# A change to a kernel

A Trainium2 kernel in raw Bass. Each change is traced through the code before it is run; then its result is given, and at the end why.

## The inputs

From the reference program:

~~~python
D_MODEL = 2048
BATCH = 1
SEQ = 256
DEPTH = 2
PLE_DIM = 256
ROPE_THETA = 10000.0
NORM_EPS = 1e-6
Q_BLOCK = 128
NEG = -1e30
FORCE = 1e6
GLA_HEADS = 8
GLA_DK = 64
GLA_DV = 128
GLA_GATE_RANK = 16
GLA_TAU = 16.0
GLA_CHUNK = 64
MLA_HEADS = 8
MLA_Q_RANK = 512
MLA_KV_RANK = 512
MLA_NOPE = 128
MLA_ROPE = 64
MLA_V = 128
NSA_HEADS = 16
NSA_KV_GROUPS = 4
NSA_HPG = NSA_HEADS // NSA_KV_GROUPS
NSA_HEAD_DIM = 128
NSA_CMP_LEN = 32
NSA_CMP_STRIDE = 16
NSA_SEL_LEN = 64
NSA_SEL_TOPK = 16
NSA_WINDOW = 512
NSA_SEL_QCHUNK = 32
FFN_HIDDEN = -(-8 * D_MODEL // (3 * 256)) * 256
AB_SPLITS = (GLA_HEADS * GLA_DK, GLA_HEADS * GLA_DK, GLA_HEADS * GLA_DV, GLA_HEADS * GLA_DV,
             GLA_GATE_RANK, MLA_Q_RANK, MLA_KV_RANK, MLA_ROPE)
AB_IN = sum(AB_SPLITS)
AB_MIX = GLA_HEADS * GLA_DV + MLA_HEADS * MLA_V
NSA_KV_W = NSA_KV_GROUPS * NSA_HEAD_DIM
NSA_SPLITS = (NSA_HEADS * NSA_HEAD_DIM,) + (NSA_KV_W,) * 6 + (3 * NSA_HEADS,)
NSA_IN = sum(NSA_SPLITS)
~~~

The reference program's inputs, by name, type and shape:

~~~text
x: float32 [1, 256, 2048]
p: float32 [2, 1, 256, 256]
positions: int32 [1, 256]
ln_mix_pre: float32 [2, 2048]
ln_mix_post: float32 [2, 2048]
ln_ffn_pre: float32 [2, 2048]
ln_ffn_post: float32 [2, 2048]
ab_w_in: float32 [1, 2048, 4176]
gla_w_alpha_up: float32 [1, 16, 512]
gla_b_alpha: float32 [1, 512]
gla_norm_w: float32 [1, 128]
mla_q_norm_w: float32 [1, 512]
mla_w_uq: float32 [1, 512, 1536]
mla_kv_norm_w: float32 [1, 512]
mla_w_ukv: float32 [1, 512, 2048]
ab_w_out: float32 [1, 2048, 2048]
nsa_w_in: float32 [1, 2048, 5168]
nsa_b_gate: float32 [1, 48]
nsa_cmp_pos: float32 [1, 2, 32, 128]
nsa_cmp_w1: float32 [1, 2, 4096, 128]
nsa_cmp_w2: float32 [1, 2, 128, 128]
nsa_w_out: float32 [1, 2048, 2048]
ffn_w_gate: float32 [2, 2048, 5632]
ffn_w_up: float32 [2, 2048, 5632]
ffn_w_down: float32 [2, 5632, 2048]
ple_w_gate: float32 [2, 2048, 2048]
ple_b_gate: float32 [2, 2048]
ple_w_proj: float32 [2, 256, 2048]
~~~

## The kernel

This version passes the check below. Parts that the changes do not touch are left out, as marked.

~~~python
from contextlib import ExitStack
import numpy as np
import concourse.bass as bass
from concourse import mybir
from concourse.alu_op_type import AluOpType as ALU
F32 = mybir.dt.float32
F32R = mybir.dt.float32r
U32 = mybir.dt.uint32
I32 = mybir.dt.int32
ACT = mybir.ActivationFunctionType
AX = mybir.AxisListType
P = 128
# ... lines 13 to 21 left out
CMP_LEN, CMP_STRIDE, NCMP = 32, 16, 15
MLA_SCALE = float((128 + 64) ** -0.5)
NSA_SCALE = float(128 ** -0.5)
GELU_C = float(2.0 * np.sqrt(2.0 / np.pi))
# ... lines 26 to 29 left out
MAGIC = 12582912.0
PI_IN = 3.1415925
ZC0, ZC1, ZC2, QG, UQN, UQR, UKK, UKV, KG, VG, GG, OUT0 = 0, 1, 2, 3, 4, 6, 7, 9, 11, 12, 14, 16
FFN0 = OUT0 + 6
# ... lines 34 to 40 stand in the diff
GATE = tuple(f + FFN_SLOTS + 2 for f in FFNS)
NSLOTS = GATE[1] + 4
W_GT = 48
W_ZC = 1104 // 3
# ... lines 45 to 59 left out
def nsa_plan():
    plan, t = {}, 0
    for g in range(3):
        for j in range(4):
# ... lines 64 to 67 left out
            plan[(SQ + 1 + g, j)] = ops
    plan[(SQ + 3, 3)] += [("st", t)]
    plan[(OUT1, 0)] = [("qt", 3), ("st", t + 1)]
    plan[(OUT1, 1)] = [("cs", 3), ("st", t + 2)]
    for k, gap in enumerate(((OUT1, 2), (OUT1, 3), (OUT1, 3), (OUT1 + 1, 0), (OUT1 + 1, 1), (OUT1 + 1, 1))):
# ... lines 73 to 75 left out
NSA_AT = nsa_plan()
PP_AT = {(OUT0, 2): 0, (OUT1 + 1, 2): 1}
OUT_UNITS = ((0, 0), (0, 1), (1, 0), (1, 1), (0, 2), (1, 2), (0, 3), (1, 3))
CP_STEP = {0: 0, 4: 1, 8: 2, 12: 3}
# ... lines 80 to 86 stand in the diff
def staged(prompt):
    plan = {}
    for slots in (range(QG, OUT0 + 1), range(L1, OUT1 + 2)):
        run = [(s, j) for s in slots for j in range(units(s))]
# ... lines 91 to 95 left out
STAGED_DVE = staged((QG, GG, GG + 1, OUT0) + tuple(range(SQ + 1, OUT1 + 2)))
def evac_stage(s):
    return None if s in (0, L1, OUT1 + 1) else 0 if QG < s <= KG else 1
class Ring:
# ... lines 100 to 107 left out
    def place(self, s, j):
        return (BASE[s] + j if isinstance(s, int) else j - self.less) % 4
# ... lines 110 to 115 left out
        self.eng, self.sem, self.n, self.i, self.per, self.base = eng, sem, 0, None, 0, 0
# ... lines 117 to 126 left out
def build(nc, T):
# ... lines 128 to 131 left out
    nsa_in, nsa_out = rows(T["nsa_w_in"][0]), rows(T["nsa_w_out"][0])
    wg, wu, wd, plg, plp = ([rows(T[n][i]) for i in range(2)] for n in (
        "ffn_w_gate", "ffn_w_up", "ffn_w_down", "ple_w_gate", "ple_w_proj"))
    w1_d = T["nsa_cmp_w1"]
# ... lines 136 to 139 left out
    with ctx:
# ... lines 141 to 146 left out
        def sem(name):
            return ctx.enter_context(nc.semaphore(name))
# ... lines 149 to 152 left out
        BL = nc.alloc_sbuf_tensor_at("BL", [P, 2, CMP_LEN, 2, 60], F32R, offset=xa0)
        raw = sb("raw", [P, 4, 2048])
        whl = sb("whl", [P, 2, 2, 2048], F32R)
        wh, wl = whl[:, 0, :, :], whl[:, 1, :, :]
        ident = sb("ident", [P, P])
# ... lines 158 to 175 left out
        GE = sb("GE", [P, 2, 4, 32])
# ... lines 177 to 184 left out
        def zt(name, off, shape, dt=F32):
            assert off + int(np.prod(shape[1:])) * 4 <= ZS, name
            return nc.alloc_sbuf_tensor_at(name, shape, dt, offset=z0 + off)
# ... lines 188 to 196 left out
        KrZ = zt("KrZ", 49792, [P, 2, SEQ])
        loga, kinv, E1 = zt("loga", 24576, [P, NT, 512]), zt("kinv", 28672, [P, NT, 512]), zt("E1", 32768, [P, NT, 512])
        qdT, kiT = zt("qdT", 36864, [P, 4, SEQ]), zt("kiT", 40960, [P, 4, SEQ])
        SS, oT = zt("SS", 45056, [P, 4, 3, P]), zt("oT", 51200, [P, 512])
        AT = [zt("ATa", 24576, [P, 2, 512]), zt("ATb", 32768, [P, 2, 512])]
        zq, KB = zt("zq", 0, [P, 2, NT, 512]), zt("KB", 8192, [P, 2, NT, 512])
        PT1 = zt("PT1", 11264, [P, 2, 384])
        SP1 = [zt("SP1a", 8192, [P, 2, 384]), zt("SP1b", 40960, [P, 2, 384])]
        vs, vw = zt("vs", 16384, [P, NT, 512]), zt("vw", 20480, [P, NT, 512])
        kcT, vcT = zt("kcT", 24576, [P, 4, SEQ]), zt("vcT", 28672, [P, 4, SEQ])
        ksT, kwT = zt("ksT", 32768, [P, 4, SEQ]), zt("kwT", 36864, [P, 4, SEQ])
# ... lines 208 to 214 stand in the diff
        PXh, PXl = zt("PXh", 51200, [P, 2, SEQ], F32R), zt("PXl", 53248, [P, 2, SEQ], F32R)
        XA, XB, PX = (XAh, XAl), (XBh, XBl), (PXh, PXl)
        XIN, XMID = (XA, XB), (XB, XA)
        PG = ctx.enter_context(nc.psum_tensor("PG", [P, 2, NT, 512], F32))
        MB = ctx.enter_context(nc.psum_tensor("MB", [P, 4, 512], F32))
# ... lines 220 to 224 left out
        unit_done, half_done = sem("unit_done"), sem("half_done")
        evac_a, evac_v = sem("evac_a"), sem("evac_v")
# ... lines 227 to 247 left out
        gb_ps, ge_a, ge_v = sem("gb_ps"), sem("ge_a"), sem("ge_v")
        gt_ps, gt_sb, gu_ps, gd_sb, gs_ok = (sem(n) for n in ("gt_ps", "gt_sb", "gu_ps", "gd_sb", "gs_ok"))
        at_zero, at_ps, at_ok, go_ps, go_sq, go_ok = (sem(n) for n in (
# ... lines 251 to 257 stand in the diff
        qe_ok, qt_ps, qt_sb = sem("qe_ok"), sem("qt_ps"), sem("qt_sb")
        cs_ps, cs_in, cs_e, cs_ok, cp_ps, pct_sb = (sem(n) for n in (
            "cs_ps", "cs_in", "cs_e", "cs_ok", "cp_ps", "pct_sb"))
        N_VIN, N_START, N_CONST = 8, 2, 6
        COPY0 = {QG: (qg, 0), KG: (kg, 0), UKV: (Vm, 0), UKV + 1: (Vm, 512), VG: (vg, 0), VG + 1: (vg, 512),
                 SVS: (vs, 0), SVW: (vw, 0)}
        block = ctx.enter_context(nc.Block())
        def shape_of(s):
            return 4, 512 if not isinstance(s, int) else W_ZC if s <= ZC2 else W_VG if s in (SVW, SGT) else 512
        def width(s):
            return shape_of(s)[0] * shape_of(s)[1]
        @block.sync
        def _(sp):
# ... lines 271 to 279 left out
            U = Ring()
            def unit(s, j, src, kc, ncol):
                if not (isinstance(s, int) and U(s) + j < 4):
                    sp.wait_ge(lo_ready, U(s) + (j - 3))
                place = U.place(s, j)
                dst = raw[:, place, 0:kc * ncol].rearrange("p (c n) -> p c n", c=kc)
                sp.dma_start(dst, src).then_inc(raw_in[place], 16)
# ... lines 287 to 307 left out
            for layer in range(2):
# ... lines 309 to 328 left out
                for i in (2, 3):
                    unit(PROJ[layer][i], 0, plp[layer][:, 0:2, 512 * i:512 * i + 512], 2, 512)
                U.loop(GATE[layer])
                with sp.Fori(0, 4) as i:
                    k_units(i + GATE[layer], plg[layer], i * 512)
# ... lines 334 to 342 stand in the diff
                            k_units(s, nsa_in, 2048 + 512 * kv[s], shape_of(s)[1])
                    U.loop(SQ)
                    with sp.Fori(0, 4) as i:
                        k_units(i + SQ, nsa_in, i * 512)
# ... lines 347 to 354 left out
        def _(pool):
# ... lines 356 to 381 left out
            for k, name in enumerate(POW):
# ... lines 383 to 393 left out
                if name == "mix1":
                    pool.wait_ge(bt_ok, 2)
                    pool.memset(VB[:, :, :, :], 0.0).then_inc(vb_zero, 1)
        @block.tensor
        def _(pe):
            mm = nc.tensor.matmul
            pstep = Steps(pe, pe_step)
            U = Ring()
# ... lines 402 to 410 left out
            def unit(s, j, X, kc=4, ncol=512, need=None, par=None, pos=None, banks=None, fine=False, mid=None, half=False):
                pe.wait_ge(hi_ready, U(s) + (j + 1))
                par = s % 2 if par is None else par
                pos = j if pos is None else pos
                bank = (lambda m: PG[:, par, m, 0:ncol]) if banks is None else banks
                k = U.place(s, j) % 2
                def product(x, w, c, m):
                    chunk = max(pos, 0) * kc + c
                    return mm(bank(m), X[x][:, chunk, m * P:(m + 1) * P], w[:, k, c * ncol:(c + 1) * ncol],
                              start=x == 0 and w is wh and c == 0 and pos in (0, -1),
                              stop=w is wl and c == kc - 1 and pos in (3, -1))
                for c in range(kc):
                    if need is not None and (c == 0 or fine and c == 2):
                        pe.wait_ge(tx_hi, need - 1 + c // 2 if fine else need)
                    for m in range(NT):
                        last = product(0, wh, c, m)
                if mid and mid[0] == 1:
                    mid[1]()
                if need is not None:
                    pe.wait_ge(tx_lo, need)
                if half:
                    pe.wait_ge(lo_ready, U(s) + (j + 1))
                    for m in range(NT):
                        for x, w in ((1, wh), (0, wl)):
                            for c in range(kc):
                                last = product(x, w, c, m)
                        if m == 0:
                            last.then_inc(half_done, 1)
                else:
                    for x, w in ((1, wh), (0, wl)):
                        if w is wl:
                            pe.wait_ge(lo_ready, U(s) + (j + 1))
                        for c in range(kc):
                            for m in range(NT):
                                last = product(x, w, c, m)
                        if x == 1 and mid and mid[0] == 2:
                            mid[1]()
                last.then_inc(unit_done, 1)
            def unit_t(s, X, x0):
# ... lines 450 to 460 left out
                last.then_inc(unit_done, 1)
            def banks_free(s):
                if isinstance(s, int) and s < 2:
                    return
                pe.wait_ge(evac_a, s - 1)
                pe.wait_ge(evac_v, s - 1)
# ... lines 467 to 628 left out
            def gap(s, j):
# ... lines 630 to 645 left out
                if (s, j) in MLA_AT:
                    t = MLA_AT[(s, j)]
                    if t == 0:
                        pe.wait_ge(qrt_sb, 1)
                        pe.wait_ge(evac_a, UKK + 2)
                        pe.wait_ge(evac_v, UKK + 2)
                    if t == 2:
                        pe.wait_ge(evac_a, UKV + 2)
                        pe.wait_ge(evac_v, UKV + 2)
# ... lines 655 to 666 left out
                if (s, j) in KT_AT:
                    k = KT_AT[(s, j)]
                    pe.wait_ge(ke_ok, k + 1)
                    if k == 1:
                        pe.wait_ge(evac_a, SVC + 1)
                    if k:
# ... lines 673 to 685 stand in the diff
                        for jj in range(4):
                            last = mm(MB[32 * jj:32 * jj + 32, 1, g * P:(g + 1) * P], GE[:, 1, g, :], w2s[:, 1, :],
                                      start=True, stop=True)
                    last.then_inc(c2_ps, 1)
                for op, g in NSA_AT.get((s, j), ()):
                    nsa_op(op, g)
            def nsa_guard(s):
                g = s - (SQ + 2)
# ... lines 694 to 699 left out
            nc.tensor.transpose(MB[:, 2, P:P + 64], vin2[:, :], ident[0:64, 0:64]).then_inc(vt_ps, 1)
# ... lines 701 to 718 left out
            def crossing(pr, X, q, ready, need=None):
# ... lines 720 to 722 left out
                def ready_and_free(b, m):
                    if b in (2, 3):
                        pe.wait_ge(evac_a, pr + 1)
# ... lines 726 to 746 left out
            for layer in range(2):
# ... lines 748 to 757 left out
                else:
                    for n, (panel, part) in enumerate(OUT_UNITS):
# ... lines 760 to 762 left out
                        pe.wait_ge(head_ok, 4 * part + 4)
# ... lines 764 to 772 left out
                for g, n in enumerate(GROUPS):
                    b = ffn_base(layer, g)
                    q0 = TQ[f"hid{layer}"] + 2 * sum(GROUPS[:g])
                    def hid_in(p):
                        pe.wait_ge(evac_v, p * 2 + (b + 2))
# ... lines 778 to 814 left out
                for s in range(GATE[0] + 1, L1 + 1):
                    banks_free(s)
                    for j in range(4):
                        if s < L1:
                            unit(s, j, XIN[0])
                        else:
                            unit(s, j, XIN[1], need=q + 2 * j + 2)
                        if j == 1:
                            fresh_in(q, s - GATE[0] - 1, panel_here)
                for s in range(L1 + 1, OUT1):
# ... lines 825 to 843 stand in the diff
            A = nc.scalar.activation
            step = Steps(act, act_step)
            U = Ring()
            def flat(t):
                return t.rearrange("p a t -> p (a t)")
            def split(s, j, w=None):
                w = w or width(s)
                place = U.place(s, j)
                act.wait_ge(raw_in[place], U.landed(s, j))
                if not (isinstance(s, int) and U(s) + j < 2):
                    act.wait_ge(unit_done, U(s) + (j - 1))
                A(wh[:, place % 2, 0:w], raw[:, place, 0:w], ACT.Copy).then_inc(hi_ready, 1)
            def split_in(X, n, q, c0, col=None, b0=0, banks=2):
                for b in range(b0, b0 + n):
                    act.wait_ge(tx_ps, q + (b + 1))
                    src = MB[:, b % banks, :]
                    if col is None:
                        A(flat(X[:, bass.ds(c0 + 2 * b, 2), :]), src, ACT.Copy).then_inc(tx_hi, 1)
                    else:
                        for c in range(2):
                            k = 2 * b + c
                            last = A(X[:, c0 + k, :], src[:, c * SEQ:(c + 1) * SEQ], ACT.Copy,
                                     scale=vcol[:, col + k:col + k + 1])
# ... lines 867 to 881 left out
            def scaled(dst, src, k):
                A(dst, src, ACT.Copy, scale=rsd[:, k, 0:1]).then_inc(evac_a, 1)
# ... lines 884 to 891 left out
            def mla_stage(t):
                if 1 <= t <= MLA_STEPS:
                    act.wait_ge(pt_done, t)
                    A(PT0[:, :, :], MB[:, 2:4, 0:384], ACT.Copy).then_inc(pt_sb, 1)
# ... lines 896 to 903 left out
            def nsa_stage(t):
                if t >= 2:
                    act.wait_ge(pv_done, MLA_STEPS + t - 1)
                    A(XMID[1][0][:, t - 2, :], MB[:, 2, 0:SEQ], ACT.Copy).then_inc(o_hi, 1)
                if t in CP_STEP:
                    g = CP_STEP[t]
                    act.wait_ge(cp_ps, g + 1)
                    A(PcT[:, g % 2, :], MB[:, 3, 0:SEQ], ACT.Copy).then_inc(pct_sb, 1)
                if t < NSA_STEPS:
                    exps(MLA_STEPS + t, SP1[t % 2])
                if 1 <= t <= NSA_STEPS:
                    act.wait_ge(pt_done, MLA_STEPS + t)
                    A(PT1[:, :, :], MB[:, 2:4, 0:384], ACT.Copy).then_inc(pt_sb, 1)
            def gla_stage(k):
                if k == 0:
                    act.wait_ge(ga_ps, 1)
                    A(loga[:, :, :], MB[:, 2:4, :], ACT.Copy).then_inc(ga_t, 1)
# ... lines 921 to 923 left out
                if k == 1:
                    act.wait_ge(gb_ps, 1)
                    A(E1[:, :, :], MB[:, 0:2, :], ACT.Exp).then_inc(ge_a, 1)
                    A(kinv[:, :, :], MB[:, 0:2, :], ACT.Exp, scale=-1.0).then_inc(ge_a, 1)
                    A(rt[:, :, :], MB[:, 2:4, :], ACT.Exp).then_inc(ge_a, 1)
                if k == 2:
                    act.wait_ge(gt_ps, 1)
                    A(flat(qdT[:, :, :]), flat(MB[:, 0:2, :]), ACT.Copy)
                    A(flat(kiT[:, :, :]), flat(MB[:, 2:4, :]), ACT.Copy).then_inc(gt_sb, 1)
                if k == 3:
                    act.wait_ge(gu_ps, 1)
                    A(flat(decs[:, :, :]), MB[:, 0, 384:400], ACT.Exp).then_inc(gd_sb, 1)
# ... lines 936 to 940 left out
            def evac(s):
                act.wait_ge(unit_done, U.end(s))
# ... lines 943 to 947 left out
                elif s in (UQN, UQN + 1, UKK, UKK + 1):
                    t, c = (QnT, 4 * (s - UQN)) if s < UKK else (KnT, 4 * (s - UKK))
                    A(flat(t[:, c:c + 2, :]), src, ACT.Copy).then_inc(evac_a, 1)
                elif s in (GG, GG + 1):
                    act.wait_ge(ge_v, 1)
                    if s == GG + 1:
                        act.wait_ge(evac_v, GG + 1)
                    act.wait_ge(rs_ok, 1)
                    for m in range(NT):
                        last = A(rt[:, m, :], PG[:, s % 2, m, :], ACT.Tanh, scale=rsh[:, 0, m:m + 1])
                    last.then_inc(evac_a, 1)
                elif s in COPY0:
                    t, c = COPY0[s]
                    w = shape_of(s)[1]
                    if s in (UKV, UKV + 1):
                        A(t[:, 0, c:c + w], src[:, 0:w], ACT.Copy).then_inc(evac_a, 1)
                    else:
                        scaled(t[:, 0, c:c + w], src[:, 0:w], 0 if s < L1 else 2)
# ... lines 966 to 975 stand in the diff
                    act.drain().then_inc(evac_a, 1)
                else:
                    act.drain().then_inc(evac_a, 1)
            def at_gap(k):
                if k == (QG, 2):
# ... lines 981 to 984 left out
                    A(AL[0:16, :], MB[0:16, 2, 0:SEQ], ACT.Copy).then_inc(al_sb, 1)
                if k == (UQR + 2, 0):
# ... lines 987 to 990 left out
                    A(KrZ[64:P, 1, :], MB[64:P, 1, 0:SEQ], ACT.Copy).then_inc(qrt_sb, 1)
# ... lines 992 to 1000 left out
                if k in PP_AT:
                    split_in(PXh, 1, TQ[f"p{PP_AT[k]}"], 0)
                if k in KT_AT:
# ... lines 1004 to 1010 stand in the diff
                    if op == "qt":
                        act.wait_ge(qt_ps, g + 1)
                        A(flat(QT[:, g % 2, :, :]), flat(PG[:, (SQ + g) % 2, :, :]), ACT.Copy).then_inc(qt_sb, 1)
# ... lines 1014 to 1018 left out
                if k == (OUT1 + 1, 1):
# ... lines 1020 to 1022 left out
            def stage(s, j):
                if j == evac_stage(s):
                    evac(s - 1)
                if (s, j) == (ZC1, 1):
                    act.wait_ge(ang_ok, 1)
                    A(sinT[:, :, :], ang[:, :, :], ACT.Sin)
# ... lines 1029 to 1038 stand in the diff
                    (vin[48:64, :], T["ln_ffn_pre"][1].rearrange("(c k) -> c k", k=P)),
                    (vin[64:68, :], T["mla_q_norm_w"][0].rearrange("(c k) -> c k", k=P)),
                    (vin[68:72, :], T["mla_kv_norm_w"][0].rearrange("(c k) -> c k", k=P)),
                    (vin2[0:32, :], T["nsa_cmp_pos"][0, 0]),
# ... lines 1043 to 1047 left out
            A(vcol[:, :], MB[:, 2, 0:72], ACT.Copy).then_inc(vt_sb, 1)
            A(posT[:, :], MB[:, 2, P:P + 64], ACT.Copy).then_inc(vt_sb, 1)
# ... lines 1050 to 1059 left out
            for layer in range(2):
                s0 = OUTS[layer]
                def mixer_panel(i, done=None):
                    s = i + s0
                    act.wait_ge(unit_done, done or U.end(s))
                    A(rt[:, 0, :], PG[:, s % 2, 0, :], ACT.Square, accum_out=ss[:, 0, bass.ds(i, 1)]).then_inc(sq_done, 1)
                    act.wait_ge(mul_done, i + (4 * layer + 1))
                    A(rt[:, 1, :], PG[:, s % 2, 1, :], ACT.Square, accum_out=ss[:, 1, bass.ds(i, 1)]).then_inc(evac_a, 1)
# ... lines 1068 to 1074 left out
                else:
                    for s in (OUT1 + 2, OUT1 + 3):
                        for j in range(4):
# ... lines 1078 to 1080 left out
                            if (s, j) == (OUT1 + 2, 1):
                                act.wait_ge(evac_a, OUT1 + 1)
# ... lines 1083 to 1085 left out
                def proj_panel(i):
                    act.wait_ge(unit_done, U.end(pr[i]))
                    src = PG[:, pr[i] % 2, :, :] if i % 2 else MB[:, 2:4, :]
                    A(PJ[:, :, i * 512:i * 512 + 512], src, ACT.Copy).then_inc(evac_a, 1)
# ... lines 1090 to 1092 left out
                A(rt[:, 0, :], PG[:, s % 2, 0, :], ACT.Square, accum_out=ss[:, 0, 3:4]).then_inc(sq_done, 1)
                act.wait_ge(unit_done, U.end(s))
                A(rt[:, 1, :], PG[:, s % 2, 1, :], ACT.Square, accum_out=ss[:, 1, 3:4]).then_inc(evac_a, 1)
                split(pr[1], 0, 1024)
                act.wait_ge(evac_v, s + 1)
# ... lines 1098 to 1103 left out
                for g, n in enumerate(GROUPS):
                    b = ffn_base(layer, g)
                    q0 = TQ[f"hid{layer}"] + 2 * sum(GROUPS[:g])
                    def gate_tanh(s):
                        act.wait_ge(unit_done, U.end(s))
                        act.wait_ge(evac_v, s)
# ... lines 1110 to 1113 left out
                        last.then_inc(evac_a, 1)
                    def down_panel(i, g, d):
                        s = i + d
                        if g == 0:
                            act.wait_ge(unit_done, U.end(s))
                            A(Fm[:, 0, bass.ds(i * 512, 512)], PG[:, s % 2, 0, :], ACT.Copy).then_inc(evac_a, 1)
                            return
                        act.drain().then_inc(evac_a, 1)
                        if g == 2:
                            act.wait_ge(add_done, i + (4 * layer + 1))
                            A(rt[:, 0, :], Fm[:, 0, bass.ds(i * 512, 512)], ACT.Square,
                              scale=rsq[:, 1 + 2 * layer, 0:1], accum_out=ss[:, 0, bass.ds(i, 1)]).then_inc(sq_done, 1)
                            act.wait_ge(evac_v, s + 1)
                            A(rt[:, 1, :], Fm[:, 1, bass.ds(i * 512, 512)], ACT.Square,
                              scale=rsq[:, 1 + 2 * layer, 1:2], accum_out=ss[:, 1, bass.ds(i, 1)]).then_inc(sq_done, 1)
# ... lines 1129 to 1139 left out
                    with act.Fori(0, n - 1) as i:
# ... lines 1141 to 1143 left out
                        act.drain().then_inc(evac_a, 1)
# ... lines 1145 to 1156 left out
                    act.drain().then_inc(evac_a, 1)
# ... lines 1158 to 1166 left out
                def gate_panel(i):
                    act.wait_ge(evac_v, i + (gt0 + 1))
                    A(Eb[:, :, :], Eb[:, :, :], ACT.Tanh, scale=0.5).then_inc(evac_a, 1)
# ... lines 1170 to 1188 left out
                if layer == 1:
# ... lines 1190 to 1194 left out
                    for m in range(NT):
                        act.wait_ge(end_add, m + 1)
                        A(Eb[:, m, :], Eb[:, m, :], ACT.Tanh, scale=0.5).then_inc(end_tanh, 1)
# ... lines 1198 to 1213 left out
        def _(v):
            V = nc.vector
            step = Steps(v, dve_step)
            U = Ring()
            def flat(t):
                return t.rearrange("p a t -> p (a t)")
            def split(s, j, w=None):
                v.wait_ge(hi_ready, U(s) + (j + 1))
                w = w or width(s)
                place = U.place(s, j)
# ... lines 1224 to 1252 left out
            def norm_stats(k):
# ... lines 1254 to 1258 left out
                V.tensor_scalar(pwi[:, 0:2], src, 1.0 / D, EPS, ALU.mult, ALU.add).then_inc(pw_req, 1)
# ... lines 1260 to 1264 left out
            def scaled(dst, src, k):
                V.tensor_scalar(dst, src, rsd[:, k, 1:2], None, ALU.mult).then_inc(evac_v, 1)
            def post_norm(name, between=lambda: None):
                step(V.tensor_reduce(pwi[:, 0:2], ss[:, :, :], AX.X, ALU.add))
                V.tensor_scalar(pwi[:, 0:2], pwi[:, 0:2], 1.0 / D, EPS, ALU.mult, ALU.add).then_inc(pw_req, 1)
                between()
                ask(name)
            def update(quarter):
                w = 512 if quarter else 256
                for c0 in range(512 * quarter, 512 * quarter + 512, w):
                    c = slice(c0, c0 + w)
                    for m in range(NT):
                        V.scalar_tensor_tensor(h[:, m, c], Fm[:, m, c], pwo[:, m:m + 1], h[:, m, c],
                                               ALU.mult, ALU.add).then_inc(upd, 1)
# ... lines 1279 to 1335 left out
            def gla_stage(k):
# ... lines 1337 to 1343 left out
                if k == 1:
                    v.wait_ge(evac_a, KG + 1)
# ... lines 1346 to 1371 left out
                if k == 5:
# ... lines 1373 to 1377 left out
                    V.tensor_scalar(pwi[:, :], pwi[:, :], 1.0 / P, EPS, ALU.mult, ALU.add).then_inc(pw_req, 1)
# ... lines 1379 to 1391 left out
            def evac(s):
                v.wait_ge(unit_done, U.end(s))
                cur[0] = s
                par = s % 2
# ... lines 1396 to 1398 left out
                elif s in (UQN, UQN + 1, UKK, UKK + 1):
                    t, c = (QnT, 4 * (s - UQN)) if s < UKK else (KnT, 4 * (s - UKK))
                    V.tensor_copy(flat(t[:, c + 2:c + 4, :]), src).then_inc(evac_v, 1)
# ... lines 1402 to 1405 left out
                elif s in (GG, GG + 1):
                    v.wait_ge(evac_a, s + 1)
                    c = 512 * (s - GG)
                    V.scalar_tensor_tensor(gg[:, :, c:c + 512], rt[:, :, :], 1.0, PG[:, par, :, :],
                                           ALU.add, ALU.mult).then_inc(evac_v, 1)
                    v.wait_ge(evac_v, s + 1)
# ... lines 1412 to 1417 left out
                elif s in COPY0:
                    t, c = COPY0[s]
                    w = shape_of(s)[1]
                    if s in (UKV, UKV + 1):
                        V.tensor_copy(t[:, 1, c:c + w], src[:, 0:w]).then_inc(evac_v, 1)
                    else:
                        scaled(t[:, 1, c:c + w], src[:, 0:w], 0 if s < L1 else 2)
                elif s == SVC:
                    scaled(KB[:, 1, 1, :], src, 2)
                    v.wait_ge(evac_v, s + 1)
                    v.sem_inc(ke_ok, 1)
                elif s in (SKC, SKS, SKW) or SQ <= s < SQ + 4:
                    if s >= SQ:
                        g = s - SQ
# ... lines 1432 to 1434 left out
                    else:
                        k = {SKC: 0, SKS: 2, SKW: 3}[s]
                        if k >= 2:
                            v.wait_ge(kt_ps, k - 1)
# ... lines 1439 to 1454 stand in the diff
                        V.tensor_scalar(vw[:, m, W_VG:512], PG[:, par, m, 0:512 - W_VG], r, None, ALU.mult)
                        last = V.scalar_tensor_tensor(gates[:, m, :], PG[:, par, m, 512 - W_VG:W_VG], r, gbias[:, :],
                                                      ALU.mult, ALU.add)
                    last.then_inc(evac_v, 1)
                    v.wait_ge(gx_e, 1)
                    step(V.tensor_scalar(gates[:, :, :], gates[:, :, :], 1.0, 0.5, ALU.add, ALU.mult))
            def lowrank_sums(k):
                for m in range(NT):
                    x = zc[:, m, 16 + 512 * k:528 + 512 * k]
                    step(V.tensor_tensor_reduce(out=rt[:, 0, :], in0=x, in1=x, scale=1.0, scalar=0.0,
                                                op0=ALU.mult, op1=ALU.add,
# ... lines 1466 to 1511 left out
            def angles():
# ... lines 1513 to 1526 left out
                V.tensor_scalar(kk[:, :, :], kk[:, :, :], TWO_PI / 4, None, ALU.add).then_inc(ang_ok, 1)
            early = set()
            def split_once(s, j):
                if (s, j) not in early:
                    split(s, j)
                    early.add((s, j))
            def at_gap(k):
# ... lines 1534 to 1536 left out
                    mla_stage(MLA_AT[k])
                if k in GLA_AT:
                    gla_stage(GLA_AT[k])
                if k == (OUT0, 1):
# ... lines 1541 to 1553 stand in the diff
                        r = slice(32 * jj, 32 * jj + 32)
                        last = V.tensor_copy(VB[r, :, jj, :], MB[r, 1, :].rearrange("p (g t) -> p g t", g=4))
                    last.then_inc(c2_v, 1)
                for op, g in NSA_AT.get(k, ()):
# ... lines 1558 to 1562 left out
            def stage(s, j):
# ... lines 1564 to 1576 left out
                if (s, j) == (ZC2, 2):
                    v.wait_ge(evac_a, ZC1 + 1)
                    lowrank_sums(0)
                if (s, j) == (QG, 1):
                    v.wait_ge(evac_a, ZC2 + 1)
                    lowrank_sums(1)
                    V.tensor_scalar(pwi[:, 0:4], pwi[:, 0:4], 1.0 / 512, EPS, ALU.mult, ALU.add).then_inc(pw_req, 1)
# ... lines 1584 to 1588 left out
                    gla_out()
                for k in STAGED_DVE.get((s, j), ()):
                    at_gap(k)
                if (s, j) in ((SKC + 1, 3), (SVC + 1, 3)):
# ... lines 1593 to 1599 stand in the diff
                        pos = posT[:, c:c + 16].rearrange("p (l g n) -> p l g n", g=1, n=1).broadcast_to([P, 16, 4, 15])
# ... lines 1601 to 1608 stand in the diff
            split_in(XA, 2, TQ["mix0"], 0, 0, 0, 4)
            split(0, 0)
            for j in range(1, 4):
                split(0, j)
# ... lines 1613 to 1618 left out
            for layer in range(2):
                s0 = OUTS[layer]
                def mixer_panel(i, done=None):
                    s = i + s0
                    v.wait_ge(unit_done, done or U.end(s))
                    v.wait_ge(wbc_in, 16 * (3 * layer + 1))
                    c = bass.ds(i * 512, 512)
                    V.tensor_tensor(Fm[:, 1, c], PG[:, s % 2, 1, :], wbc[:, c], ALU.mult).then_inc(mul_done, 1)
                    v.wait_ge(sq_done, i + (12 * layer + 1))
                    V.tensor_tensor(Fm[:, 0, c], PG[:, s % 2, 0, :], wbc[:, c], ALU.mult).then_inc(evac_v, 1)
# ... lines 1629 to 1645 left out
                def last_rows():
                    V.tensor_tensor(Fm[:, 1, 1536:D], PG[:, s % 2, 1, :], wbc[:, 1536:D], ALU.mult).then_inc(evac_v, 1)
                    split(pr[1], 0, 1024)
                    v.wait_ge(evac_v, s + 1)
                    v.sem_inc(evac_v, 2)
# ... lines 1651 to 1653 left out
                V.tensor_tensor(Fm[:, 0, 1536:D], PG[:, s % 2, 0, :], wbc[:, 1536:D], ALU.mult).then_inc(mul_done, 1)
                v.wait_ge(mul_done, 4 * layer + 4)
                v.wait_ge(evac_a, s + 1)
# ... lines 1657 to 1661 left out
                for g, n in enumerate(GROUPS):
                    b = ffn_base(layer, g)
                    q0 = TQ[f"hid{layer}"] + 2 * sum(GROUPS[:g])
                    def silu(s):
                        v.wait_ge(evac_a, s + 1)
                        V.scalar_tensor_tensor(Eb[:, :, :], Eb[:, :, :], 1.0, PG[:, b % 2, :, :],
                                               ALU.add, ALU.mult).then_inc(evac_v, 1)
                    def hidden(s):
                        v.wait_ge(unit_done, U.end(s))
                        v.wait_ge(evac_v, s)
                        V.tensor_tensor(Hb[:, :, :], Eb[:, :, :], PG[:, (b + 1) % 2, :, :],
                                        ALU.mult).then_inc(evac_v, 1)
                    def down_panel(i, g, d):
                        s = i + d
                        v.wait_ge(unit_done, U.end(s))
                        c = bass.ds(i * 512, 512)
                        if g == 0:
                            V.tensor_copy(Fm[:, 1, c], PG[:, s % 2, 1, :]).then_inc(evac_v, 1)
# ... lines 1680 to 1683 left out
                        V.tensor_tensor(Fm[:, 1, c], PG[:, s % 2, 1, :], Fm[:, 1, c], ALU.add).then_inc(evac_v, 1)
# ... lines 1685 to 1740 left out
                def gate_add(i):
                    s = i + gt0
                    v.wait_ge(unit_done, U.end(s))
# ... lines 1744 to 1746 left out
                    V.tensor_tensor(Eb[:, 1, :], PG[:, s % 2, 1, :], wbc[:, c], ALU.add).then_inc(evac_v, 1)
                def gate_mul(i):
                    s, c = i + gt0, bass.ds(i * 512, 512)
                    v.wait_ge(evac_a, s + 1)
                    step(V.scalar_tensor_tensor(Eb[:, :, :], Eb[:, :, :], 1.0, PJ[:, :, c], ALU.add, ALU.mult))
                    V.scalar_tensor_tensor(h[:, :, c], Eb[:, :, :], 0.5, h[:, :, c],
                                           ALU.mult, ALU.add).then_inc(h_ok, 1)
# ... lines 1754 to 1762 left out
                V.tensor_tensor(Fm[:, 0, c], PG[:, s % 2, 0, :], Fm[:, 0, c], ALU.add).then_inc(add_done, 1)
                v.wait_ge(unit_done, U.end(s))
                V.tensor_tensor(Fm[:, 1, c], PG[:, s % 2, 1, :], Fm[:, 1, c], ALU.add).then_inc(evac_v, 1)
                v.wait_ge(evac_v, s + 1)
                v.sem_inc(evac_v, 2)
# ... lines 1768 to 1773 left out
                if layer == 1:
# ... lines 1775 to 1784 left out
                    def end_in(m):
                        V.tensor_tensor(Eb[:, m, :], PG[:, s % 2, m, :], wbc[:, c], ALU.add).then_inc(end_add, 1)
# ... lines 1787 to 1789 left out
                    def end_out(m):
                        V.scalar_tensor_tensor(h[:, m, c], Eb[:, m, :], 0.5, h[:, m, c],
                                               ALU.mult, ALU.add).then_inc(h_ok, 1)
# ... lines 1793 to 1795 left out
                    v.wait_ge(unit_done, U.end(s))
# ... lines 1797 to 1835 left out
~~~

## The check

Each version is built for the chip and then run in the instruction-level simulator with its race detector on. The run must end, and the outputs must be finite and agree with the reference within bounds. A version can fail by a data race, a semaphore race, a deadlock, NaN or inf, wrong values, a read of memory that it has not written, or a refusal by the build. The simulator fills memory that was never written with NaN and refuses most reads of bytes that still belong to an earlier tile.

## Change 1, to the kernel above

~~~diff
--- before.py
+++ after.py
@@ -34,7 +34,7 @@
 GROUPS = (4, 4, 3)
 FFN_SLOTS = sum(2 * n + 4 for n in GROUPS)
 L1 = FFN0 + FFN_SLOTS + 6
-SKC, SVC, SKS, SW1, SKW, SVS, SVW, SGT, SQ, OUT1 = (L1 + i for i in (0, 1, 2, 3, 4, 5, 6, 7, 8, 12))
+SKC, SVC, SKS, SKW, SVS, SVW, SGT, SQ, OUT1 = (L1 + i for i in (0, 1, 2, 3, 4, 5, 6, 7, 11))
 FFN1 = OUT1 + 6
 OUTS, FFNS = (OUT0, OUT1), (FFN0, FFN1)
 PROJ = tuple((f - 2, f - 1, f + FFN_SLOTS, f + FFN_SLOTS + 1) for f in FFNS)
@@ -80,7 +80,7 @@
 GLA_AT = {(GG, 1): 0, (GG, 2): 1, (GG, 3): 2, (GG + 1, 0): 3, (GG + 1, 1): 4, (GG + 1, 2): 5}
 KT_AT = {(SKC + 1, 1): 0, (SVC + 1, 1): 1, (SKS + 1, 1): 2, (SKW + 1, 1): 3}
 def units(s):
-    return 1 if UQN <= s < KG or any(s in p for p in PROJ) else 4
+    return 1 if UQN <= s < KG or any(s in p for p in PROJ) else 8 if s == SKW else 4
 BASE = [0]
 for _s in range(NSLOTS):
     BASE.append(BASE[-1] + units(_s))
@@ -208,7 +208,8 @@
         BT = zt("BT", 40960, [P, CMP_LEN, 60])
         VB = zt("VB", 24576, [P, 4, 4, P])
         QT = zt("QT", 48640, [P, 2, 4, SEQ])
-        GX, GU = zt("GX", 48640, [60, 2, P]), zt("GU", 49664, [60, 2, P])
+        GC = zt("GC", 48640, [120, 2, 2 * P])
+        GX, GU = zt("GX", 50688, [P, 2, 60]), zt("GU", 51168, [P, 2, 60])
         Fm, PJ = zt("Fm", 0, [P, NT, D]), zt("PJ", 16384, [P, NT, D])
         Eb, Hb = zt("Eb", 32768, [P, NT, 512]), zt("Hb", 36864, [P, NT, 512])
         wbc, pp = zt("wbc", 40960, [P, D]), zt("pp", 49152, [P, NT, PLE])
@@ -251,7 +252,7 @@
             "at_zero", "at_ps", "at_ok", "go_ps", "go_sq", "go_ok"))
         ke_ok, kt_ps, kt_sb = sem("ke_ok"), sem("kt_ps"), sem("kt_sb")
         bt_ok, bh_ok, bl_ok = sem("bt_ok"), sem("bh_ok"), sem("bl_ok")
-        ge_x, ge_e, ge_ok = sem("ge_x"), sem("ge_e"), sem("ge_ok")
+        gc_a, gc_v, ge_x, ge_e = sem("gc_a"), sem("gc_v"), sem("ge_x"), sem("ge_e")
         gl_ps, gl_ok = sem("gl_ps"), sem("gl_ok")
         c2_ps, c2_a, c2_v, vb_zero = sem("c2_ps"), sem("c2_a"), sem("c2_v"), sem("vb_zero")
         gx_e = sem("gx_e")
@@ -334,9 +335,11 @@
                 if layer == 0:
                     kv = {SKC: 0, SVC: 1, SKS: 2, SVS: 3, SKW: 4, SVW: 5}
                     for s in range(L1, SQ):
-                        if s == SW1:
+                        if s == SKW:
                             for j in range(4):
-                                unit(s, j, w1_d[j // 2, :, 16 * (j % 2):16 * (j % 2) + 16, :], 16, P)
+                                c = slice(4 * j, 4 * j + 4)
+                                unit(s, 2 * j, nsa_in[:, c, 2048 + 512 * kv[s]:2560 + 512 * kv[s]], 4, 512)
+                                unit(s, 2 * j + 1, w1_d[j // 2, :, 16 * (j % 2):16 * (j % 2) + 16, :], 16, P)
                         elif s == SGT:
                             k_units(s, nsa_in, 4608 + W_VG, W_VG)
                         else:
@@ -673,13 +676,17 @@
                         pe.wait_ge(kt_sb, k)
                     four_heads(lambda b: MB[:, 2 + b, :], lambda c, m: KB[:, k % 2, m, c * P:(c + 1) * P])\
                         .then_inc(kt_ps, 1)
-                if (s, j) == (SW1 + 1, 2):
-                    pe.wait_ge(ge_ok, 1)
+                if (s, j) == (SVS, 2):
+                    pe.wait_ge(gc_a, 1)
+                    pe.wait_ge(gc_v, 1)
                     pe.wait_ge(tx_lo, TQ["p1"])
                     for kv in range(2):
-                        last = nc.tensor.transpose(MB[:, 0, 64 * kv:64 * kv + 60], GU[:, kv, :], ident[0:60, 0:60])
+                        o = MB[:, 0, 60 * kv:60 * kv + 60]
+                        mm(o, GC[:, kv, 0:P], ident[0:120, 0:60], start=True, stop=False)
+                        mm(o, GC[:, kv, 0:P], ident[0:120, 60:120], start=False, stop=False)
+                        last = mm(o, GC[0:60, kv, P:2 * P], ident[0:60, 0:60], start=False, stop=True)
                     last.then_inc(gl_ps, 1)
-                if (s, j) == (SW1 + 2, 2):
+                if (s, j) == (SVW, 2):
                     pe.wait_ge(gl_ok, 1)
                     mm(MB[:, 0, 0:P], w2s[:, 0, :], GE[:, 0, :, :].rearrange("p g n -> p (g n)"), start=True, stop=True)
                     for g in range(4):
@@ -825,19 +832,19 @@
                     banks_free(s)
                     nsa_guard(s)
                     for j in range(units(s)):
-                        if s == SW1:
-                            kv, k, buf = j // 2, j % 2, U.place(s, j) % 2
+                        if s == SKW and j % 2:
+                            kv, k, buf = j // 4, j // 2 % 2, U.place(s, j) % 2
                             pe.wait_ge(hi_ready, U(s) + j + 1)
                             pe.wait_ge(lo_ready, U(s) + j + 1)
                             pe.wait_ge(bl_ok, kv + 1)
                             for l in range(16):
-                                for part in range(2):
-                                    last = mm(PG[0:60, s % 2, kv, 0:2 * P], BL[:, kv, 16 * k + l, part, :],
-                                              whl[:, :, buf, l * P:(l + 1) * P],
-                                              start=(k == l == part == 0), stop=(k == part == 1 and l == 15))
+                                last = mm(MB[0:120, 1, 2 * P * kv:2 * P * kv + 2 * P],
+                                          BL[:, kv, 16 * k + l, :, :].rearrange("p a n -> p (a n)"),
+                                          whl[:, :, buf, l * P:(l + 1) * P],
+                                          start=(kv == k == l == 0), stop=(k == 1 and l == 15), skip_group_check=True)
                             last.then_inc(unit_done, 1)
                         else:
-                            unit(s, j, XIN[1], *shape_of(s))
+                            unit(s, j, XIN[1], *shape_of(s), pos=j // 2 if s == SKW else j)
                         gap(s, j)
         @block.scalar
         def _(act):
@@ -966,10 +973,6 @@
                 elif s == SVC:
                     act.wait_ge(pw_done, POW.index("mix1") + 1)
                     scaled(KB[:, 1, 0, :], src, 2)
-                elif s == SW1:
-                    act.wait_ge(ge_x, 1)
-                    A(GU[:, :, :], GU[:, :, :], ACT.Tanh, scale=GELU_C / 2).then_inc(ge_e, 1)
-                    act.drain().then_inc(evac_a, 1)
                 elif s == SGT:
                     act.wait_ge(evac_v, SGT + 1)
                     A(gates[:, :, :], gates[:, :, :], ACT.Tanh, scale=0.5).then_inc(gx_e, 1)
@@ -1004,7 +1007,10 @@
                     n = KT_AT[k]
                     act.wait_ge(kt_ps, n + 1)
                     A(flat((kcT, vcT, ksT, kwT)[n][:, :, :]), flat(MB[:, 2:4, :]), ACT.Copy).then_inc(kt_sb, 1)
-                if k == (SW1 + 2, 2):
+                if k == (SVS, 2):
+                    act.wait_ge(ge_x, 1)
+                    A(GU[:, :, :], GU[:, :, :], ACT.Tanh, scale=GELU_C / 2).then_inc(ge_e, 1)
+                if k == (SVW, 2):
                     act.wait_ge(c2_ps, 1)
                     A(flat(KcT[:, :, :]), MB[:, 0, 0:P], ACT.Copy).then_inc(c2_a, 1)
                 for op, g in NSA_AT.get(k, ()):
@@ -1029,10 +1035,13 @@
                     A(cosT[:, :, :], kk[:, :, :], ACT.Sin).then_inc(trig_ok, 1)
                 for k in STAGED_ACT.get((s, j), ()):
                     at_gap(k)
-                if (s, j) in ((SKC + 1, 3), (SVC + 1, 3)):
-                    n = s - SKC - 1
+                if (s, j) in ((SVC + 1, 0), (SKS + 1, 0)):
+                    n = s - SVC - 1
                     act.wait_ge(bt_ok, n + 1)
                     A(BL[:, n, :, 0, :], BT[:, :, :], ACT.Copy).then_inc(bh_ok, 1)
+                if (s, j) == (SVS, 0):
+                    act.wait_ge(unit_done, U(SVS))
+                    A(GC[:, 0, :], MB[0:120, 1, 0:2 * P], ACT.Copy).then_inc(gc_a, 1)
             vins = [(vin[0:16, :], T["ln_mix_pre"][0].rearrange("(c k) -> c k", k=P)),
                     (vin[16:32, :], T["ln_ffn_pre"][0].rearrange("(c k) -> c k", k=P)),
                     (vin[32:48, :], T["ln_mix_pre"][1].rearrange("(c k) -> c k", k=P)),
@@ -1439,16 +1448,6 @@
                         dst, done = (lambda m: KB[:, k % 2, m, :]), ke_ok
                     rope(lambda m: PG[:, par, m, :].rearrange("p (h x e) -> p h x e", x=2, e=64),
                          lambda m: dst(m).rearrange("p (h x e) -> p h x e", x=2, e=64), cosT, sinT, 64, done, evac_v)
-                elif s == SW1:
-                    step(V.tensor_copy(GU[:, :, :], PG[0:60, par, :, P:2 * P]))
-                    V.tensor_tensor(GX[:, :, :], PG[0:60, par, :, 0:P], GU[:, :, :], ALU.add).then_inc(evac_v, 1)
-                    v.wait_ge(evac_v, s + 1)
-                    step(V.tensor_tensor(GU[:, :, :], GX[:, :, :], GX[:, :, :], ALU.mult))
-                    step(V.tensor_scalar(GU[:, :, :], GU[:, :, :], 0.044715, 1.0, ALU.mult, ALU.add))
-                    V.tensor_tensor(GU[:, :, :], GU[:, :, :], GX[:, :, :], ALU.mult).then_inc(ge_x, 1)
-                    v.wait_ge(ge_e, 1)
-                    step(V.tensor_scalar(GU[:, :, :], GU[:, :, :], 1.0, 0.5, ALU.add, ALU.mult))
-                    V.tensor_tensor(GU[:, :, :], GX[:, :, :], GU[:, :, :], ALU.mult).then_inc(ge_ok, 1)
                 elif s == SGT:
                     for m in range(NT):
                         r = rsd[:, 2, m:m + 1]
@@ -1541,13 +1540,19 @@
                     split_in(XB, 4, TQ["gla"], 8, banks=4)
                 if k in PP_AT:
                     split_in(PX, 1, TQ[f"p{PP_AT[k]}"], 0)
-                if k == (SW1 + 1, 2):
+                if k == (SVS, 2):
                     v.wait_ge(gl_ps, 1)
+                    step(V.tensor_copy(flat(GX[:, :, :]), MB[:, 0, 0:120]))
+                    step(V.tensor_tensor(GU[:, :, :], GX[:, :, :], GX[:, :, :], ALU.mult))
+                    step(V.tensor_scalar(GU[:, :, :], GU[:, :, :], 0.044715, 1.0, ALU.mult, ALU.add))
+                    V.tensor_tensor(GU[:, :, :], GU[:, :, :], GX[:, :, :], ALU.mult).then_inc(ge_x, 1)
+                    v.wait_ge(ge_e, 1)
+                    step(V.tensor_scalar(GU[:, :, :], GU[:, :, :], 1.0, 0.5, ALU.add, ALU.mult))
                     for kv in range(2):
-                        last = V.tensor_copy(GE[:, kv, :, 0:NCMP], MB[:, 0, 64 * kv:64 * kv + 60].rearrange(
-                            "p (g n) -> p g n", g=4))
+                        last = V.tensor_tensor(GE[:, kv, :, 0:NCMP], *(t[:, kv, :].rearrange(
+                            "p (g n) -> p g n", g=4) for t in (GX, GU)), ALU.mult)
                     last.then_inc(gl_ok, 1)
-                if k == (SW1 + 2, 2):
+                if k == (SVW, 2):
                     v.wait_ge(vb_zero, 1)
                     v.wait_ge(c2_ps, 1)
                     for jj in range(4):
@@ -1593,7 +1598,7 @@
                     n = s - SKC - 1
                     v.wait_ge(kt_sb, n + 1)
                     if n:
-                        v.wait_ge(bh_ok, 1)
+                        v.wait_ge(bl_ok, 1)
                     src = (kcT, vcT)[n][:, :, :].rearrange("p g (n l) -> p l g n", l=16)
                     for a in range(2):
                         c = 32 * n + 16 * a
@@ -1601,8 +1606,13 @@
                         last = V.tensor_tensor(BT[:, 16 * a:16 * a + 16, :].rearrange("p l (g n) -> p l g n", g=4),
                                                src[:, :, :, a:a + 15], pos, ALU.add)
                     last.then_inc(bt_ok, 1)
+                if (s, j) == (SVS, 0):
+                    v.wait_ge(unit_done, U(SVS))
+                    v.wait_ge(gc_a, 1)
+                    V.tensor_copy(GC[:, 1, :], MB[0:120, 1, 2 * P:4 * P]).then_inc(gc_v, 1)
+                if (s, j) in ((SVC + 1, 1), (SKS + 1, 1)):
+                    n = s - SVC - 1
                     v.wait_ge(bh_ok, n + 1)
-                    v.wait_ge(bt_ok, n + 1)
                     V.tensor_tensor(BL[:, n, :, 1, :], BT[:, :, :], BL[:, n, :, 0, :].bitcast(F32),
                                     ALU.subtract).then_inc(bl_ok, 1)
             v.wait_ge(vt_sb, 2)
~~~

### Trace

1. The diff, in order.
 - Slots: SW1 is removed, later slots move down one, and `units(SKW)` is 8.
 - SBUF: GC is added at 48640; GX and GU move to 50688 and 51168 with a new shape.
 - Semaphores: ge_ok goes, gc_a and gc_v come.
 - Sync: SKW's stream alternates nsa_in and w1 units.
 - PE gaps: (SVS,2) sums GC into MB bank 0; (SVW,2) holds the second compression product.
 - PE slot: SKW's odd units go into MB bank 1 with M=120.
 - ACT: the SW1 evac goes, the tanh moves to gap (SVS,2), the BL hi copies move, and a GC copy is added.
 - DVE: the SW1 evac goes, the GELU moves to the gap, one wait changes to bl_ok, a GC copy is added, and the BL lo step moves.

2. Slot arithmetic. FFN_SLOTS = 22+12 = 34, so L1 = 62, SKC 62, SVC 63, SKS 64, SKW 65, SVS 66, SVW 67, SGT 68, SQ 69, OUT1 73. Does the ring survive? SW1 and SKW had 4+4 units, and SKW now has 8, so BASE from SVS on is unchanged and still divides by 4 where the loops rely on `j - self.less`. The evac counts lose one slot, and SW1's one evac_a and one evac_v go with it, so `evac_a >= s - 1` still names the right slot. SQ and OUT1 change parity, but the printed lines index PG by `s % 2` or `(SQ + g) % 2`. The omitted loops are not printed.

3. SKW's units. Sync j=0 sends nsa chunks 0:4 as unit 0 and w1[0, 0:16] as unit 1; j=1 sends units 2 and 3 (kv 0, k 1); j=3 ends with unit 7 (kv 1, k 1). PE gives unit 0 pos 0, unit 6 pos 3, so start falls at pos 0 and stop at pos 3. For odd units `kv, k = j // 4, j // 2 % 2` gives 1:(0,0), 3:(0,1), 5:(1,0), 7:(1,1), matching sync. Both kinds are 2048 wide, so `width(s)` fits.

4. Accumulation in MB bank 1. The out is [120, 256], the lhsT [128, 120], the rhs [128, 2, 128]. `start=(kv == k == l == 0)` is true for unit 1, l=0 only. Does kv=1, without a start, add to old data? The Trainium skill (PSUM) says a first matmul clears the bits of the whole 2 KiB bank over the quadrants written; M=120 covers all four. Columns 256:512 therefore have clear bits and the first kv=1 product overwrites. Printed gap work in between is KT k=2 at (SKW,1), on banks 2 and 3. `skip_group_check` covers the group without a start.

5. Who frees bank 1 before (SKW,1)? The mix1 crossing used MB. PE at L1 unit 3 waits `tx_lo` up to q+8, which covers mix1's last split, the hi read preceding the lo one. The next printed user of bank 1 is the product at (SVW,2), behind gl_ok, which follows gl_ps, which follows gc_a and gc_v. Closed.

6. BL order. BT for n=0 is written by DVE at (63,3); ACT copies hi at (64,0) after bt_ok 1; DVE forms lo at (64,1) after bh_ok 1; DVE rewrites BT at (64,3) after bl_ok 1, which covers both readers. For n=1 hi is at (65,0), lo at (65,1). The removed `bt_ok` wait is carried by ACT, which waited on it before bh_ok. PE needs bl_ok 1 at (65,1) and bl_ok 2 at (65,5), both supplied before their units can stall DVE.

7. GC. At stage (66,0) ACT waits `unit_done` for all 8 SKW units, writes GC[:,0] from columns 0:256, and increments gc_a; DVE waits the same and gc_a, then reads 256:512. The gc_a wait keeps the two readers of one bank apart. PE waits on both before reading.

8. Bytes. GC is 2*256*4 = 2048, ending at 50688; GX is 480, ending at 51168; GU ends at 51648. GU covers 448 bytes of PXh (51200). Is PXh live? It is written for layer 0 and again at (OUT1+1,2); PE's layer 0 projection reads precede gl_ps, which DVE waits on. GC also covers the tail of wbc and part of pp, layer 0 data used before stage (66,0) by the printed code. BT ends at 48640, just below GC. QT overlaps all three; its first ACT write follows qt_ps, after PE passed gl_ok, so DVE's reads are over.

9. The sums. `GC[:, kv, 0:P]` against ident columns 0:60 gives hi·wh, against 60:120 gives lo·wh, and rows 0:60 of the second half give hi·wl. The old sum also held lo·wl, a negligible term. Each kv starts its own group after the other is stopped; the second start clears bits, not data. Result [128, 60] lies at 60*kv, matching `MB[:, 0, 0:120]`.

10. GELU. x is copied to GX; GU = (0.044715x²+1)x; tanh uses GELU_C/2 = sqrt(2/π); then (t+1)/2, times x into GE. Each dependent DVE op passes through `step`, and ge_x and ge_e fence the tanh. The TT operands are SBUF on the same partitions. No unwritten byte is read: GX and GU are full at 120 columns.

11. Could the ge_x/ge_e exchange deadlock? DVE at its stage for gap (SVS,2) waits on ACT's stage for the same gap, while ACT's splits feed DVE and the reverse. The body of `staged` and ACT's table are left out, so exact positions cannot be checked. The old code had a comparable exchange: DVE at (SKC+1,3) waits kt_sb for gap (SKC+1,1), and ACT waits bt_ok at the same stage, so ACT's response comes no more than two stages late. DVE's `prompt` set excludes SVS, and `split_once` exists in DVE for splits made ahead. No printed line closes a cycle, though this remains the open point.

12. The later gap. KT k=3 at (SVS,1) needs ke_ok 4, raised by DVE's rope at (SVS,0). The (SVW,2) product needs gl_ok, which DVE raises within its gap work for (SVS,2), several units earlier. c2 results still come before SQ's NSA operations at SQ+1. No cycle appears there.

13. Weighing. The riskiest new access is the kv=1 write in MB bank 1 without a start, closed by the bank-wide clear of unit 1. The remaining risk is a deadlock from the unprinted staging of gap (SVS,2), followed by a hidden use of MB bank 1 or a parity assumption. Nothing printed leads to a failure, so the forecast is a pass.

Verdict before the run: it passes the check (chance of passing: 66 in 100).

### Result

The version passed the check. It also gave the right result on a Trainium2 chip.

## Why change 1 passed

A near version failed with a data race:

~~~text
PsumBankConflict: PSUM bank conflict (core 0): DVE READ(MB) and the earlier Activation READ(MB) both use PSUM bank 5, partitions 0-31, and nothing orders them: the earlier instruction is Activation instruction #472 and engine DVE is only synchronized with Activation instructions through #471.
Prior Instruction I-12617 : ACT Activation wait:S[unit_done]>=235 out=[dt.float32@GC_134_set:[[512, 120], [1, 256]]] in=[dt.float32@MB_set+512:[[2048, 120], [1, 256]], 0, 1, 0] func=ActivationFunctionType.Copy  update:S[gc_a]++1
[cut]
~~~

From that version to this one:

~~~diff
--- before.py
+++ after.py
@@ -1609,4 +1609,5 @@
                 if (s, j) == (SVS, 0):
                     v.wait_ge(unit_done, U(SVS))
+                    v.wait_ge(gc_a, 1)
                     V.tensor_copy(GC[:, 1, :], MB[0:120, 1, 2 * P:4 * P]).then_inc(gc_v, 1)
                 if (s, j) in ((SVC + 1, 1), (SKS + 1, 1)):
~~~

The weakest place is the hand-over of MB bank 1. The last SKW product raises `unit_done` to 235, and two engines then read that bank: ACT takes columns 0:256 into `GC[:, 0, :]`, DVE columns 256:512 into `GC[:, 1, :]`. The columns are disjoint but the bank and the partitions are shared.

The line that keeps them apart is `v.wait_ge(gc_a, 1)`, ahead of DVE's copy. `gc_a` is raised by ACT's copy itself, so DVE starts after that read completes. ACT's copy waits only on `unit_done`, so this wait adds no direct circle.

The near version lacked that line. Both engines then waited only on `U(SVS)`, and the message shows it: DVE READ(MB) against Activation #472, whose printed text is the `GC` copy with `unit_done` >=235 and `gc_a`++1, in PSUM bank 5, with DVE ordered only through #471. Bank 5 is MB bank 1 after PG's four banks.

The deciding rule, one engine at a time per bank and quadrant, comes from the message. The Trainium skill's page on PSUM agrees and includes ScalarE-read against VectorE-read at disjoint columns. The near version on a chip: not run.

The trace in hindsight. The forecast was right. Step 7 decided it, naming `gc_a` as what "keeps the two readers of one bank apart".

Step 2 is false in "still divides by 4": BASE is 235 at SVS and 247 at SQ, and 247 leaves 3. The unit counts are nevertheless unchanged, since SKW's 8 replace 4 + 4. Step 12 is false in placing DVE's rope for SKW at (SVS,0): `evac_stage` returns 1 for slot 66, and `if j == evac_stage(s):`, printed for ACT, then calls `evac(s - 1)` at (SVS,1); DVE's own call is left out, and the run shows no deadlock there.

Step 11 rested on the left-out staging and guessed "no more than two stages late"; the run settles that no deadlock arises there. Step 2's loops and step 13's hidden users of MB bank 1 also lay in left-out lines; the pass settles them for the simulator, and the chip gave the right result. Step 13 ranked the kv=1 write as riskiest, while the near version broke at the two reads that step 7 closes.

To carry over. When a change lets ScalarE and VectorE each evacuate part of one PSUM bank in the same quadrant after the same TensorE count, check that one copy waits on the other's completion, even where both only read disjoint columns.
